# A change to a kernel

A Trainium2 kernel in Tile. Each change is traced through the code before it is run; then its result is given, and at the end why.

## The inputs

From the reference program:

~~~python
D_MODEL = 1024
BATCH = 1
SEQ = 1024
DEPTH = 1
N_META = 16
ATT_HEAD_DIM = 64
ATT_HEADS = D_MODEL // 128
ATT_WIDTH = ATT_HEADS * ATT_HEAD_DIM
Q_BLOCK = 128
SSM_WIDTH = D_MODEL // 2
SSM_GROUP_CH = 16
SSM_GROUPS = SSM_WIDTH // SSM_GROUP_CH
SSM_STATE = 64
DT_MIN = 0.001
DT_MAX = 0.1
IN_COLS = 3 * ATT_WIDTH + SSM_WIDTH + 2 * D_MODEL
MOE_GROUPS = 4
EXPERTS_PER_GROUP = 8
N_EXPERTS = MOE_GROUPS * EXPERTS_PER_GROUP
INNER_TOP_K = 2
EXPERT_FF = D_MODEL // 2
MOE_BLOCK = 128
RMS_EPS = 1e-6
NEG_BIG = -1e30
kernel_name = "hybrid_stickbreak_s5_hmoe_block"
_drawn_inputs = setup_inputs
def setup_inputs(seed: int = 0) -> dict:
    key = jax.random.key(seed)
    ks = jax.random.split(key, 32)
    nrm = jax.random.normal
    f32 = jnp.float32
    D, G, P, C, S = D_MODEL, SSM_GROUPS, SSM_STATE, SSM_GROUP_CH, SSM_WIDTH
    lam_im0 = math.pi * jnp.arange(P, dtype=f32)
    return {
        "x": nrm(ks[0], (BATCH, SEQ, D), f32),
        "meta_tokens": nrm(ks[1], (N_META, D), f32),
        "norm_mix_g": 1.0 + 0.01 * nrm(ks[2], (DEPTH, D), f32),
        "w_in": nrm(ks[3], (DEPTH, D, IN_COLS), f32) * D ** -0.5,
        "ssm_lambda_re": -0.5 + 0.01 * nrm(ks[4], (DEPTH, G, P), f32),
        "ssm_lambda_im": lam_im0 + 0.01 * nrm(ks[5], (DEPTH, G, P), f32),
        "ssm_log_dt": jax.random.uniform(ks[6], (DEPTH, G), f32, math.log(DT_MIN), math.log(DT_MAX)),
        "ssm_b_re": nrm(ks[7], (DEPTH, G, P, C), f32) * (2 * C) ** -0.5,
        "ssm_b_im": nrm(ks[8], (DEPTH, G, P, C), f32) * (2 * C) ** -0.5,
        "ssm_c_re": nrm(ks[9], (DEPTH, G, C, P), f32) * P ** -0.5,
        "ssm_c_im": nrm(ks[10], (DEPTH, G, C, P), f32) * P ** -0.5,
        "ssm_d": nrm(ks[11], (DEPTH, S), f32),
        "ssm_glu_w": nrm(ks[12], (DEPTH, S, S), f32) * S ** -0.5,
        "ssm_glu_b": 0.01 * nrm(ks[13], (DEPTH, S), f32),
        "w_branch_attn": nrm(ks[14], (DEPTH, ATT_WIDTH, D), f32) * ATT_WIDTH ** -0.5,
        "w_branch_ssm": nrm(ks[15], (DEPTH, S, D), f32) * S ** -0.5,
        "w_out": nrm(ks[16], (DEPTH, D, D), f32) * D ** -0.5,
        "norm_ffn_g": 1.0 + 0.01 * nrm(ks[17], (DEPTH, D), f32),
        "router_group_w": nrm(ks[18], (DEPTH, D, MOE_GROUPS), f32) * D ** -0.5,
        "router_group_b": 0.01 * nrm(ks[19], (DEPTH, MOE_GROUPS), f32),
        "router_expert_w": nrm(ks[20], (DEPTH, D, N_EXPERTS), f32) * D ** -0.5,
        "router_expert_b": 0.01 * nrm(ks[21], (DEPTH, N_EXPERTS), f32),
        "expert_w1": nrm(ks[22], (DEPTH, N_EXPERTS, D, EXPERT_FF), f32) * D ** -0.5,
        "expert_w3": nrm(ks[23], (DEPTH, N_EXPERTS, D, EXPERT_FF), f32) * D ** -0.5,
        "expert_w2": nrm(ks[24], (DEPTH, N_EXPERTS, EXPERT_FF, D), f32) * EXPERT_FF ** -0.5,
        "norm_final_g": 1.0 + 0.01 * nrm(ks[25], (D,), f32),
    }
def setup_inputs(seed=0):
    import zlib
    import numpy as np
    out = dict(_drawn_inputs(seed))
    spreads = {}
    factors = {'meta_tokens': 4.266,
     'norm_mix_g': 3.888,
     'ssm_lambda_re': 8.0,
     'ssm_glu_b': 7.956,
     'norm_ffn_g': 2.861,
     'router_group_b': 3.491,
     'router_expert_b': 4.307,
     'norm_final_g': 5.606}
    for name, (base, spread) in spreads.items():
        noise = np.random.default_rng([zlib.crc32(name.encode()), seed]).standard_normal(out[name].shape)
        drawn = base * np.exp(spread * noise) if base else spread * noise
        out[name] = jnp.asarray(drawn.astype(out[name].dtype))
    for name, factor in factors.items():
        out[name] = (out[name] * factor).astype(out[name].dtype)
    return out
~~~

## The kernel

This version passes the check below. Parts that the changes do not touch are left out, as marked.

~~~python
import math
from itertools import chain, islice
from contextlib import ExitStack
import numpy as np
import concourse.bass as bass
import concourse.tile as tile
from concourse import mybir
from concourse._compat import with_exitstack
from concourse.masks import make_identity
F32 = mybir.dt.float32
F32R = mybir.dt.float32r
BF = mybir.dt.bfloat16
# ... lines 13 to 15 left out
OP = mybir.AluOpType
PSUM = bass.MemoryType.PSUM
DRAM = bass.MemoryType.DRAM
D = 1024
S = 1024
NM = 16
L = S + NM
NT = S // 128
KD = D // 128
HD = 64
G = 32
CH = 16
T = 8
NCH = L // T
NE = 32
FF = 512
EPS = 1e-6
BIG = 1.0e30
RN = 12582912.0
OOB = 1 << 24
SSM_STEPS = 24
WA, WB = 20, 28
# ... lines 38 to 44 stand in the diff
CHV = ((0, 272), (272, 656), (656, 1040))
CH2 = ((NM, NM + 512), (NM + 512, L))
def _f(ap):
    return ap.bitcast(F32)
def weave(main, fill, n_main, n_fill):
    done = 0
    for k in range(n_main):
        next(main, None)
        while done * n_main < (k + 1) * n_fill:
            next(fill, None)
            done += 1
def drain(*gens):
    for g in gens:
        for _ in g:
            pass
@with_exitstack
def tile_block(ctx, tc, i, out):
    nc = tc.nc
    V, A, P = nc.vector, nc.scalar, nc.gpsimd
    def pool(c, name, bufs=1, side=None, **kw):
        return c.enter_context(tc.tile_pool(name=name, bufs=bufs, side=side, reuse_waits="tile", **kw))
    def bcast(src, n):
        return bass.AP(tensor=src.tensor, offset=src.offset, ap=[[0, 128], [1, n]])
    con = pool(ctx, "con")
    dr = pool(ctx, "dr", space=DRAM)
    ident = con.tile([128, 128], F32, name="ident")
    make_identity(nc, ident)
# ... lines 72 to 77 stand in the diff
    tab_d = dr.tile([1024, NE * 4], I32, name="tab_d")
    ye_d = dr.tile([2 * S, D], F32, name="ye_d")
    def split(h, l, src, heng=None, leng=None):
        a = (A if heng is None else heng).copy(h, src)
        return a.ins, (V if leng is None else leng).tensor_sub(l, src, _f(h)).ins
    def rstd(p, r, ss, part=None):
        n, w = ss.shape
        a = p.tile([128, w], F32, name=f"rs_a{w}")[:n]
        b = p.tile([128, w], F32, name=f"rs_b{w}")[:n]
        t = p.tile([128, w], I32, name=f"rs_t{w}")[:n]
        V.tensor_scalar(a, ss, 1.0 / D, EPS if part is None else part, op0=OP.mult, op1=OP.add)
        V.tensor_scalar(t, a.bitcast(I32), 1, None, op0=OP.logical_shift_right)
        V.tensor_scalar(r.bitcast(I32), t, -1.0, 1597463007.0, op0=OP.mult, op1=OP.add)
        V.tensor_scalar(a, a, -0.5, None, op0=OP.mult)
        for _ in range(3):
# ... lines 93 to 99 left out
    def scale(other, dst, x, r, g):
        if other:
            A.activation(dst, x, AF.Copy, scale=r)
            P.tensor_mul(dst, dst, g)
        else:
            V.scalar_tensor_tensor(dst, x, r, g, op0=OP.mult, op1=OP.mult)
    def mm3(ps, wh, wl, xh, xl, first, last):
        nc.tensor.matmul(ps, lhsT=wh, rhs=xh, start=first, stop=False)
        nc.tensor.matmul(ps, lhsT=wh, rhs=xl, start=False, stop=False)
        nc.tensor.matmul(ps, lhsT=wl, rhs=xh, start=False, stop=last)
    with ExitStack() as ca:
        ps = pool(ca, "ps", space=PSUM)
        cw = ExitStack()
        wp = pool(cw, "wp", side="right")
        def load_w(srcs, pl=wp, bufs=2):
            r = wp.tile([128, 8, 128], F32, name="wr", bufs=2)
            k0 = 0
            for s in srcs:
                n = s.shape[1]
                nc.sync.dma_start(r[:, k0:k0 + n, :], s)
                k0 += n
            h = pl.tile([128, 8, 128], F32R, name="wh", bufs=bufs)
            l = pl.tile([128, 8, 128], F32R, name="wl", bufs=bufs)
            split(h[:, :k0], l[:, :k0], r[:, :k0])
            return h, l
# ... lines 125 to 131 stand in the diff
            gp = pool(cx, "gp", bufs=2, side="right")
            def proj(col, chunks, evac):
                h, l = load_w([win[:, :, col:col + 128]])
                for n0, n1 in chunks:
                    t = ps.tile([128, 512], F32, name="mm", bufs=2)
                    for k in range(KD):
                        mm3(t[:, :n1 - n0], h[:, k, :], l[:, k, :], xh[:, k, n0:n1], xl[:, k, n0:n1], k == 0, k == KD - 1)
                    evac(t, n0, n1)
                    yield
            def gates(ms):
                for m in ms:
                    def ev_g(t, n0, n1):
                        gt = gp.tile([128, 512], F32, name="gt")
                        A.activation(gt, t, AF.Sigmoid)
                        nc.sync.dma_start(gate_d[m * 128:m * 128 + 128, n0 - NM:n1 - NM], gt)
                    yield from proj(2048 + m * 128, CH2, ev_g)
            gen = gates(range(16))
            with ExitStack() as c2:
                par = pool(c2, "par")
                with ExitStack() as c1:
                    p = pool(c1, "n1", bufs=2)
                    g = p.tile([128, D], F32, name="g", bufs=1)
                    def norms(lu, mark):
# ... lines 155 to 158 left out
                        tp = ps.tile([128, 512], F32, name="qk", bufs=2)
                        for _ in range(WA):
                            nc.tensor.matmul(tp, lhsT=z[:, :128], rhs=z, start=True, stop=True)
                        V.memset(ss, 1.0)
                        for g_, (t0, t1) in enumerate(NG):
                            xs = {}
                            for t in range(t0, t1):
                                n = 128 if t else NM
                                x = xs[t] = p.tile([128, D], F32, name="x", bufs=XB)
                                nc.sync.dma_start(x[:n], i["x"][(t - 1) * 128:t * 128, :] if t else i["meta"])
                                if t == GT:
                                    nc.sync.dma_start(g, bcast(i["norm_mix_g"], D))
                                sq = p.tile([128, D], BF, name="sq", bufs=1)
                                A.activation(sq[:n], x[:n], AF.Square, accum_out=ss[:n, t:t + 1])
                            drain(islice(lu, NL[g_]))
                            rstd(p, r[:, t0:t1], ss[:, t0:t1])
                            for t in range(t0, t1):
                                n, c0 = (128, NM + (t - 1) * 128) if t else (NM, 0)
                                xn = p.tile([128, D], F32, name="xn", bufs=2)
                                scale(NS[t], xn[:n], xs[t][:n], r[:n, t:t + 1], g[:n])
                                for hf in range(2):
                                    tp = ps.tile([128, 4, 128], F32, name="tr", bufs=3)
                                    for q in range(4):
                                        k = hf * 4 + q
                                        nc.tensor.transpose(tp[:, q, :n], xn[:n, k * 128:k * 128 + 128], ident[:n, :n])
                                    ks = slice(hf * 4, hf * 4 + 4)
                                    A.copy(xh[:, ks, c0:c0 + n], tp[:, :, :n])
                                    mark.append(V.tensor_sub(xl[:, ks, c0:c0 + n], tp[:, :, :n],
                                                             _f(xh[:, ks, c0:c0 + n])).ins)
                        yield
                    def load_u():
                        for b in range(4):
                            U.append(load_w([win[:, :, 1536 + b * 128:1664 + b * 128]], p, UB))
                            ut.append(p.tile([128, T, NCH], F32, name="ut", bufs=4))
                            yield
                    def ssm_in():
                        for n0, n1 in CHV:
                            for b in range(4):
                                t = ps.tile([128, 512], F32, name="mm", bufs=2)
                                for k in range(KD):
                                    mm3(t[:, :n1 - n0], U[b][0][:, k, :], U[b][1][:, k, :], xh[:, k, n0:n1], xl[:, k, n0:n1],
                                        k == 0, k == KD - 1)
                                A.copy(ut[b][:, :, n0 // T:n1 // T], t[:, :n1 - n0].rearrange("p (c t) -> p t c", t=T))
                                if n1 == L:
                                    nc.sync.dma_start(u_d[b * 128:b * 128 + 128], ut[b])
                                yield
# ... lines 205 to 207 left out
                    drain(norms(lu, mark))
                    sp_ = ssm_prep(tc, par, i, bcast, prep)
                    si = ssm_in()
                    for _ in range(PRE):
                        next(si)
                    with tc.issue_after(mark[-1]):
                        drain(sp_)
                    drain(si)
                with ExitStack() as c1:
                    sm = ssm(tc, pool(c1, "ssm"), ps, ident, u_d, y_d, prep)
                    weave(sm, gen, SSM_STEPS, SF)
                    drain(sm)
            P.memset(ei, OOB)
            nc.sync.dma_start(tab_d.rearrange("(a p) w -> p a w", p=128), ei[:, None, :].to_broadcast([128, 8, 128]))
# ... lines 222 to 259 stand in the diff
            M = [[mp.tile([128, 4, 512], F32R, name=n, bufs=b).rearrange("p a (b c) -> p (a b) c", b=2) for _ in range(2)]
                 for n, b in MQ]
            wop = [pool(ctx, "wo0"), None]
            wo = i["w_out"].rearrange("(k p) c -> p k c", p=128)
            W = [None, None]
            def load_wo(hf):
                W[hf] = []
                for q in range(4):
                    if hf:
                        hl = [wop[1].tile([128, 2, 512], F32R, name="w1", bufs=8) for _ in range(2)]
                    else:
                        if q % 2 == 0:
                            pg = [wop[0].tile([128, 4, 512], F32R, name="w", bufs=4) for _ in range(2)]
                        hl = [x[:, q % 2 * 2:q % 2 * 2 + 2] for x in pg]
                    W[hf] += [[x[:, k] for x in hl] for k in range(2)]
                    r = wp.tile([128, 2, 512], F32, name="wr", bufs=2)
# ... lines 276 to 306 stand in the diff
                if m >= 2:
                    next(w0, None)
            c5.close()
            wop[1] = pool(ctx, "wo1")
            drain(load_wo(1))
            cw.close()
            rp = pool(ctx, "raw", side="right")
            rt = out_proj(tc, c4, pool, ps, i, ident, M, W, h2_d, hg_d, tab_d, rstd, bcast, con, con3, ei)
    moe(tc, ctx, pool, i, ident, rt, ye_d, tab_d, h2_d, hg_d, split, con, out, rp, mp, *wop, scale)
def ssm_prep(tc, p, i, bcast, out):
    nc = tc.nc
    V, A, P = nc.vector, nc.scalar, nc.gpsimd
    def W(name, shape=(128, G), dt=F32, bufs=1):
# ... lines 320 to 324 left out
    sg, nsg = W("sgn", (128, 1)), W("nsgn", (128, 1))
    V.memset(sg[0:64], 1.0)
    V.memset(sg[64:128], -1.0)
    V.tensor_scalar(nsg, sg, -1.0, None, op0=OP.mult)
    def rnd(o, x, scale):
        V.tensor_scalar(o, x, scale, RN, op0=OP.mult, op1=OP.add)
        V.tensor_scalar(o, o, -RN, None, op0=OP.add)
    def exp(o, x):
# ... lines 333 to 340 left out
        V.tensor_scalar(a, a, 1.0, None, op0=OP.add)
        V.tensor_scalar(k, k, 127.0, 8388608.0, op0=OP.add, op1=OP.mult)
        V.tensor_copy(e, k)
        V.tensor_mul(o, a, _f(e))
    dt, th, z, mag = W("dt"), W("th"), W("z"), W("mag")
    exp(dt, ld)
    yield
# ... lines 348 to 350 left out
    yield
# ... lines 352 to 364 left out
    V.scalar_tensor_tensor(s, s, 1.0, q, op0=OP.add, op1=OP.mult)
# ... lines 366 to 368 left out
    V.tensor_scalar(c, c, 1.0, None, op0=OP.add)
# ... lines 370 to 375 left out
    yield
    Lr, Li = W("Lr", (128, T + 1, G)), W("Li", (128, T + 1, G))
# ... lines 378 to 381 left out
    BA, BB = (W(n, (128, G, CH)) for n in ("BA", "BB"))
    t1, t2 = (BB.rearrange("p g c -> p (g c)")[:, n * 4 * G:(n + 1) * 4 * G].rearrange("p (a g) -> p a g", a=4) for n in range(2))
    n = 1
    while n < T:
# ... lines 386 to 399 left out
    wr, wi, wt = W("wr"), W("wi"), W("wt")
    for _ in range(3):
        V.tensor_mul(wt, s, s)
        V.tensor_mul(wr, c, c)
        V.tensor_mul(wi, c, s)
        V.tensor_sub(c, wr, wt)
        V.tensor_scalar(s, wi, 2.0, None, op0=OP.mult)
    f1, f2 = BA[:, :, 0:8], BA[:, :, 8:16]
    def powers(nm, top, r1, i1):
        R, I = W(nm + "r", (128, G, top + 1)), W(nm + "i", (128, G, top + 1))
# ... lines 410 to 428 left out
    yield
# ... lines 430 to 448 left out
    yield
    X, X2, C1, C2, u1 = (W(n, (128, G, CH)) for n in ("X", "X2", "C1", "C2", "u1"))
    for x, x2, src in ((X, X2, i["b"]), (C1, C2, i["c"])):
        nc.sync.dma_start(x, src)
        nc.sync.dma_start(x2[0:64], src[64:128])
        nc.sync.dma_start(x2[64:128], src[0:64])
# ... lines 455 to 458 left out
    V.tensor_scalar(X2, X2, nsg, None, op0=OP.mult)
# ... lines 460 to 465 left out
    V.tensor_scalar(C1, C1, sg, None, op0=OP.mult)
    V.tensor_scalar(C2, C2, -1.0, None, op0=OP.mult)
    out.update(pa=pa, pb=pb, Lr=Lr, Li=Li, d8=d8, BA=BA, BB=BB, C1=C1, C2=C2, sg=sg, nsg=nsg, dd=dd)
def ssm(tc, p, ps, ident, u_d, y_d, prep):
    nc = tc.nc
    V, A, P = nc.vector, nc.scalar, nc.gpsimd
    pa, pb, Lr, Li, d8, BA, BB, C1, C2, sg, nsg, dd = (
        prep[n] for n in ("pa", "pb", "Lr", "Li", "d8", "BA", "BB", "C1", "C2", "sg", "nsg", "dd"))
    def W(name, shape=(128, G), dt=F32, bufs=1):
# ... lines 475 to 479 left out
    for blk in range(4):
        gs = slice(8 * blk, 8 * blk + 8)
# ... lines 482 to 488 left out
        yield
# ... lines 490 to 498 left out
        yield
        GT, tmp, ET = W("GT", (128, 8, T + 1, CH), bufs=2), W("tmp", (128, 8, T + 1, CH)), W("ET", (128, 8, T, CH))
        V.tensor_mul(GT, bj(C1, T + 1), lj(Lr, T + 1))
        V.tensor_mul(tmp, bj(C2, T + 1), lj(Li, T + 1))
        V.tensor_add(GT, GT, tmp)
        V.tensor_mul(ET, bj(BA, T), lj(Lr, T, True))
        V.tensor_mul(tmp[:, :, :T], bj(BB, T), lj(Li, T, True))
        V.tensor_add(ET, ET, tmp[:, :, :T])
        yield
        E = W("E", (128, 8, 128), bufs=2)
        for g0 in (0, 4):
            tp = ps.tile([128, 4, 128], F32, name="tr", bufs=3)
            for g in range(4):
                nc.tensor.transpose(tp[:, g], ET[:, g0 + g].rearrange("p a b -> p (a b)"), ident)
            A.copy(E[:, g0:g0 + 4], tp)
        KP = W("KP", (CH, 8, 128))
        for g0 in (0, 4):
            tp = ps.tile([128, 4, 128], F32, name="tr", bufs=3)
            for g in range(4):
                nc.tensor.matmul(tp[:CH, g], lhsT=BA[:, 8 * blk + g0 + g], rhs=GT[:, g0 + g, 0:T].rearrange("p a b -> p (a b)"),
                                 start=True, stop=True)
            A.copy(KP[:, g0:g0 + 4], tp[:CH])
        dg = W("dg", (CH, 8, CH))
        V.tensor_mul(dg, dd[:, gs, None].to_broadcast([CH, 8, CH]), ident[:CH, None, :CH].to_broadcast([CH, 8, CH]))
        V.tensor_add(KP[:, :, 0:CH], KP[:, :, 0:CH], dg)
        M = Ms[blk % 2]
        for ti in range(T):
            nc.sync.dma_start(M[ti * CH:ti * CH + CH, :, CH * ti:], KP[:, :, :128 - CH * ti])
        yield
        U = W("U", (128, 8, NCH), bufs=2)
        for ti in range(T):
            nc.sync.dma_start(U[ti * CH:ti * CH + CH],
                                bass.AP(tensor=u_d.tensor, offset=u_d.offset + blk * 128 * L + ti * NCH,
                                        ap=[[L, CH], [CH * L, 8], [1, NCH]]))
        R, m, St = W("R", (128, 8, N)), W("mm_", (128, 8, N)), W("St", (128, 8, N))
        for g0, g1 in ((0, 3), (3, 6), (6, 8)):
            bp = ps.tile([128, 3, N], F32, name="qk", bufs=2)
# ... lines 536 to 541 left out
        V.scalar_tensor_tensor(R, m, sg, R, op0=OP.mult, op1=OP.add)
        yield
# ... lines 544 to 549 left out
        V.scalar_tensor_tensor(R, m, nsg, R, op0=OP.mult, op1=OP.add)
        yield
        Y = W("Y", (128, 8, 128), bufs=1)
        for h in range(2):
            yp = ps.tile([128, 512], F32, name="qk", bufs=2).rearrange("p (a b) -> p a b", a=4)
            for g in range(4):
                gg = h * 4 + g
                nc.tensor.matmul(yp[:, g], lhsT=GT[:, gg, 1:T + 1].rearrange("p a b -> p (a b)"), rhs=R[:, gg, 1:N],
                                 start=True, stop=False)
                nc.tensor.matmul(yp[:, g], lhsT=M[:, gg], rhs=U[:, gg, 2:NCH], start=False, stop=True)
            qq = W("qq", (128, 4, 128))
            A.activation(qq, yp, AF.Square)
            V.tensor_scalar(qq, qq, 0.044715, 1.0, op0=OP.mult, op1=OP.add)
            V.tensor_mul(qq, qq, yp)
            A.activation(qq, qq, AF.Sigmoid, scale=2 * math.sqrt(2 / math.pi))
            V.tensor_mul(Y[:, h * 4:h * 4 + 4], qq, yp)
# ... lines 566 to 572 stand in the diff
    yl = p.tile([128, 4, S], F32R, name="yl", bufs=1)
    yd = y_d.rearrange("f t c -> f (t c)")
    def load(k, q):
        y = p.tile([128, 512], F32, name="y", bufs=2)
        nc.sync.dma_start(y, yd[k * 128:k * 128 + 128, q * 512:q * 512 + 512])
        return y
    for k in range(4):
        for q in range(2):
            c = slice(q * 512, q * 512 + 512)
            split(yh[:, k, c], yl[:, k, c], load(k, q))
    yield
    wg = i["glu_w"].rearrange("(k p) c -> p k c", p=128)
# ... lines 585 to 600 stand in the diff
    V, A, P = nc.vector, nc.scalar, nc.gpsimd
# ... lines 602 to 608 stand in the diff
                a, b = slice(64 * e, 64 * e + 64), slice(64 - 64 * e, 128 - 64 * e)
                A.copy(qs[e][a, m:m + n], t[a, :n])
                V.tensor_sub(qs[e][b, m:m + n], t[a, :n], _f(qs[e][a, m:m + n]))
        def ev_k(t, n0, n1):
            n = n1 - n0
            for e in range(2):
# ... lines 615 to 623 stand in the diff
            tp = ps.tile([128, 4, 2, HD], F32, name="tr", bufs=3)
            k0 = max(n0 - NM, 0) // 128
            m = (n1 - NM) // 128 - k0
            for kt in range(k0, k0 + m):
                c0 = NM + kt * 128 - n0
# ... lines 629 to 634 stand in the diff
            V.tensor_sub(Vt[:, k0:k0 + m, :, 1, :], tp[:, :m], _f(Vt[:, k0:k0 + m, :, 0, :]))
# ... lines 636 to 648 stand in the diff
                    W = NM + 128 * (qi + 1)
                    be = p.tile([128, L], F32, name="be", bufs=4)
                    pr = p.tile([128, L], F32, name="pr", bufs=2)
                    nch = (W + 511) // 512
                    step = -(-W // nch // 8) * 8
                    for c0 in range(0, W, step):
                        c1 = min(W, c0 + step)
# ... lines 656 to 666 stand in the diff
                    wts.append(be)
                yield
                po = ps.tile([128, 512], F32, name="pv", bufs=1)[:, :256]
                q1 = 2 * j + 1
                items = [(8, 2)] + [(kt, 2) for kt in range(q1)] + [(q1, 1)]
                for b0 in range(0, len(items), 2):
                    blk = items[b0:b0 + 2]
                    tp = ps.tile([128, 2, 2, 128], F32, name="tr", bufs=3)
                    wh = p.tile([128, 2, 2, 128], F32R, name="wth", bufs=3)
                    wl = p.tile([128, 2, 2, 128], F32R, name="wtl", bufs=3)
                    for s, (kt, nq) in enumerate(blk):
                        n = 128 if kt < 8 else NM
                        c0 = NM + kt * 128 if kt < 8 else 0
                        for q in range(2 - nq, 2):
                            nc.tensor.transpose(tp[:n, s, q], wts[q][:, c0:c0 + n], ident)
                    reg = [(128 if kt < 8 else NM, s, 2 - nq) for s, (kt, nq) in enumerate(blk)]
                    if len(reg) == 2 and reg[0][0] == 128 and reg[1][2] == 0:
                        reg = [(128, slice(0, 2), slice(0, 2))]
# ... lines 685 to 713 stand in the diff
    V, A, P = nc.vector, nc.scalar, nc.gpsimd
    p = pool(c4, "op", bufs=2)
    tri = con.tile([128, 128], BF, name="tri")
    ones = con.tile([128, 128], BF, name="ones")
    V.memset(ones, 1.0)
    P.affine_select(out=tri, in_=ones, pattern=[[1, 128]], base=0, channel_multiplier=-1, compare_op=OP.is_gt, fill=0.0)
    ie = con.tile([128, NE], F32, name="ie")
    P.iota(ie, pattern=[[1, NE]], base=0, channel_multiplier=0, allow_small_or_imprecise_dtypes=True)
    eg = con.tile([128, 4, 8], F32, name="eg")
    P.iota(eg, pattern=[[1, 4], [0, 8]], base=0, channel_multiplier=0, allow_small_or_imprecise_dtypes=True)
    tokf = con.tile([128, NT], F32, name="tokf")
    P.iota(tokf, pattern=[[128, NT]], base=0, channel_multiplier=1, allow_small_or_imprecise_dtypes=True)
    pay = con.tile([128, NT, 2, 4], I32, name="pay")
    P.iota(pay, pattern=[[128, NT], [0, 2], [0, 4]], base=0, channel_multiplier=1)
# ... lines 728 to 737 left out
    g2 = p.tile([128, D], F32, name="g2", bufs=1)
    nc.scalar.dma_start(g2, bcast(i["norm_ffn_g"], D))
    OH = con.tile([128, NT, NE], BF, name="OH")
    srow = _f(ei)
    P.iota(srow, pattern=[[NE, 128]], base=0, channel_multiplier=0, allow_small_or_imprecise_dtypes=True)
    num = p.tile([128, NT, 2], F32, name="num", bufs=1)
    P.iota(num[:, :, 0:1], pattern=[[0, NT], [0, 1]], base=0, channel_multiplier=1, allow_small_or_imprecise_dtypes=True)
    P.iota(num[:, :, 1:2], pattern=[[128, NT], [0, 1]], base=-2048, channel_multiplier=0, allow_small_or_imprecise_dtypes=True)
# ... lines 746 to 752 left out
    for t in range(NT):
        ts = slice(t * 128, t * 128 + 128)
        h2 = p.tile([128, D], F32, name="h2")
        hg = p.tile([128, KD, 128], F32, name="hg", bufs=1)
        xl.append(nc.sync.dma_start(h2, i["x"][ts, :]).ins)
        c = slice(t % 2 * 128, t % 2 * 128 + 128)
# ... lines 759 to 762 left out
        parts = ((0, 512), (512, 1024)) if t < NT - 1 else CL
        for n, (c0, c1) in enumerate(parts):
            cs, w, hf = slice(c0, c1), c1 - c0, c0 // 512
            wc = slice(c0 - hf * 512, c1 - hf * 512)
            o = ps.tile([128, 512], F32, name="mm", bufs=2)[:, :w]
# ... lines 768 to 775 left out
            P.tensor_mul(hg[:, :, c0 // KD:c1 // KD], *(x[:, cs].rearrange("p (q k) -> p k q", k=KD) for x in (h2, g2)))
            tp = ps.tile([128, 4, 128], F32, name="tr", bufs=3)
            hT = p.tile([128, 4, 128], F32, name="hT", bufs=2)
            for k in range(w // 128):
                nc.tensor.transpose(tp[:, k], h2[:, c0 + k * 128:c0 + k * 128 + 128], ident)
            A.copy(hT[:, :w // 128], tp[:, :w // 128])
            for k in range(w // 128):
                nc.tensor.matmul(lp[:, :36], lhsT=hT[:, k], rhs=rw[:, c0 // 128 + k], start=(c0 + k == 0), stop=(c0 + k * 128 + 128 == D))
            if c1 < D:
                V.tensor_scalar(ss[:, n:n + 1], ss[:, n:n + 1], 1.0 / D, ss[:, n - 1:n] if n else EPS, op0=OP.mult, op1=OP.add)
        rstd(p, r, ss[:, n:n + 1], ss[:, n - 1:n])
        put, hold, mm = route(nc, tc, p, ps, t, lp, r, rb, lgs[t % 2], ie, eg, tri, ones, OH, tokf, pay, tab_d, puts, srow, nb, acc, idx, rows[:, t])
# ... lines 788 to 793 left out
    lp = ps.tile([128, 512], F32, name="qk", bufs=2)
    for t in range(NT):
        nc.tensor.matmul(lp[:, :NE], lhsT=ones, rhs=OH[:, t], start=(t == 0), stop=(t == NT - 1))
    with tc.issue_after(mm):
        for _ in range(WB):
# ... lines 799 to 806 left out
        V.tensor_scalar(ov, ov, RN, None, op0=OP.add)
        V.tensor_scalar(ov, ov, -RN, 0.0, op0=OP.add, op1=OP.max)
        V.tensor_tensor_scan(cum, one, ov, 0.0, op0=OP.mult, op1=OP.add)
# ... lines 810 to 818 left out
def route(nc, tc, p, ps, t, lp, r, rb, lg, ie, eg, tri, ones, OH, tokf, pay, tab_d, puts, srow, nb, acc, idx, di):
    V, A, P = nc.vector, nc.scalar, nc.gpsimd
# ... lines 821 to 824 left out
    gl, el = lg[:, 32:40], lg[:, 0:32]
# ... lines 826 to 829 left out
    V.max(mg, gl)
    V.max_index(ng, mg, gl)
# ... lines 832 to 840 left out
    rp = ps.tile([128, 512], F32, name="qk", bufs=2)
# ... lines 842 to 844 left out
    V.tensor_scalar(c[:, 3:4], c[:, 1:2], c[:, 2:3], float(S), op0=OP.is_gt, op1=OP.mult)
    V.tensor_scalar(pay[:, t, 0, 1:2], c[:, 3:4], tokf[:, t:t + 1], None, op0=OP.add)
    V.tensor_scalar(c[:, 3:4], c[:, 3:4], -1.0, float(S), op0=OP.mult, op1=OP.add)
    V.tensor_scalar(pay[:, t, 1, 1:2], c[:, 3:4], tokf[:, t:t + 1], None, op0=OP.add)
    dl, sa, sb = w("dl", 5), w("sa", 5), w("sb", 5)
    V.tensor_scalar(dl[:, :4], gl[:, :4], mg[:, 0:1], None, op0=OP.subtract)
    V.tensor_sub(dl[:, 4:5], me[:, 1:2], me[:, 0:1])
    A.activation(sa, dl, AF.Sigmoid)
    A.activation(sb, dl, AF.Sigmoid, scale=-1.0)
# ... lines 854 to 857 left out
    for k in range(2):
        V.tensor_copy(_f(pay[:, t, k, 3:4]), r)
    V.tensor_mul(_f(pay[:, t, 0, 2:3]), sb[:, 4:5], d)
    V.tensor_mul(_f(pay[:, t, 1, 2:3]), sa[:, 4:5], d)
# ... lines 862 to 864 left out
        V.scalar_tensor_tensor(cd, pf, 0.0, oh, op0=OP.add, op1=OP.mult, accum_out=df[:, k:k + 1])
# ... lines 866 to 869 left out
    for k in range(2):
        mm = nc.tensor.matmul(rp[:, NE:NE + 1], lhsT=slot, rhs=nb[:, t, k:k + 1], start=(k == 0), stop=(k == 1)).ins
    hold = V.tensor_add(idx if t == NT - 1 else acc, rp[:, NE:NE + 1], acc).ins
    rows = tab_d.rearrange("s (e w) -> (s e) w", w=4)
    def put():
        for k in range(2):
            q = P.indirect_dma_start(out=rows, out_offset=bass.IndirectOffsetOnAxis(ap=di[:, k:k + 1], axis=0),
                                     in_=pay[:, t, k], in_offset=None)
            for other in puts:
                tc.declare_no_dep(q.ins, other, reason="every token and expert has a row of its own")
            puts.append(q.ins)
    return put, hold, mm
def moe(tc, ctx, pool, i, ident, rt, ye_d, tab_d, h2_d, hg_d, split, con, out, rp, mp, wop, wop1, scale):
    nc = tc.nc
    V, A, P = nc.vector, nc.scalar, nc.gpsimd
# ... lines 885 to 892 left out
    with ExitStack() as c:
        ps = pool(c, "psb", space=PSUM)
        p = pool(c, "ex", bufs=2)
        rowr = [wop1.tile([128, 2, 512], F32R, name="w1", bufs=8) for _ in range(8)]
        row = [_f(x).rearrange("p a b -> p (a b)") for x in rowr]
        hh, hl = (rowr[7][:, n].rearrange("p (a b) -> p a b", a=4) for n in range(2))
        xg, ss = row[:XG], p.tile([128, FF], F32, name="mid", bufs=1)
        ys = lambda e: row[XG + (e - NE + LAST) % YB]
# ... lines 901 to 904 left out
        src = []
        num = {}
        def add(key, ap, shape):
            num[key] = len(src)
            src.append((ap, shape))
        for e in range(NE + 1):
# ... lines 911 to 914 left out
            for u in range(2):
                if e:
                    add((e - 1, u, 2), w2[e - 1, :, u * 2:u * 2 + 2, :], [128, 2, D])
# ... lines 918 to 920 left out
        def page(pl, nm, b, shape, r=False):
            t = pl.tile([128, 4, FF], F32R, name=nm, bufs=b)
            return view(t if r else _f(t), shape)
# ... lines 924 to 926 left out
        def load(n):
            if n < len(src) and n not in raws:
                raws[n] = ring(n, src[n][1])
                nc.sync.dma_start(raws[n], src[n][0])
        def unit(n):
            if n not in units:
                load(n)
                pl, nm, b = (mp, "ms", 2) if len(units) % 3 == 2 else (wop, "w", 4)
# ... lines 935 to 952 left out
        def xt(e):
# ... lines 954 to 956 left out
            for q in range(2):
                tp = ps.tile([128, 4, 128], F32, name="tr", bufs=2)
# ... lines 959 to 966 left out
        parts = []
# ... lines 968 to 997 left out
        def ht():
            tp = ps.tile([128, 4, 128], F32, name="tr", bufs=2)
# ... lines 1000 to 1002 left out
        def down(e):
# ... lines 1004 to 1019 left out
            if e >= NE - LAST:
                yh, yl = last[e] = [wop1.tile([128, 2, 512], F32R, name="w1", bufs=8).rearrange("p a b -> p (a b)") for _ in range(2)]
# ... lines 1022 to 1029 left out
        def ahead(e):
            for n in range(num[e, 0, 0], len(src)):
                load(n)
        def places():
            at = ring(len(src), [128, 2, D])
# ... lines 1035 to 1054 left out
        for e in range(NE):
# ... lines 1056 to 1059 left out
            if e == NE - 1:
                ahead(e)
                hot, at = places()
                res = tiles(len(src) + 2, h2_d, 0)
            drain(g)
# ... lines 1065 to 1104 left out
        for t in range(NT):
# ... lines 1106 to 1108 left out
            with tc.issue_after(pace[t - LAG]) if t >= LAG else ExitStack():
                for n in range(2):
                    cs = slice(n * 512, n * 512 + 512)
                    nm, b = (("a1", "a3")[n], 2) if t % 3 < 2 else (f"o{n}", 1)
# ... lines 1113 to 1127 left out
def more_blocks(tc, c, pool, pe, big, ps, i, ident, rt, nov, hg_d, ye_d, tab_d):
    nc = tc.nc
    V, A, P = nc.vector, nc.scalar, nc.gpsimd
    IO = bass.IndirectOffsetOnAxis
    with ExitStack() as c:
# ... lines 1133 to 1136 left out
        P.iota(pid, pattern=[[0, 1]], base=0, channel_multiplier=1, allow_small_or_imprecise_dtypes=True)
        row = p.tile([128, 8], F32, name="row")
        P.iota(row, pattern=[[1, 8]], base=0, channel_multiplier=8, allow_small_or_imprecise_dtypes=True)
        row2 = p.tile([128, 4], F32, name="row2")
        P.iota(row2, pattern=[[1, 4]], base=0, channel_multiplier=4, allow_small_or_imprecise_dtypes=True)
        with tc.For_i(0, nov, 1):
# ... lines 1143 to 1167 left out
            for q in range(2):
                tp = ps.tile([128, 4, 128], F32, name="tr", bufs=2)
# ... lines 1170 to 1184 left out
            tp = ps.tile([128, 4, 128], F32, name="tr", bufs=2)
# ... lines 1186 to 1245 left out
~~~

## The check

Each version is built for the chip and then run in the instruction-level simulator with its race detector on. The run must end, and the outputs must be finite and agree with the reference within bounds. A version can fail by a data race, a semaphore race, a deadlock, NaN or inf, wrong values, a read of memory that it has not written, or a refusal by the build. The simulator fills memory that was never written with NaN and refuses most reads of bytes that still belong to an earlier tile. Tile gives a tile its slot at its first write; tiles of one tag take their slots in the order in which the code first writes them, while other ready work may be reordered; a deadlock over slots is found when the kernel is built.

## Change 1, to the kernel above

~~~diff
--- before.py
+++ after.py
@@ -38,7 +38,8 @@
 NS = 0, 1, 0, 0, 1, 0, 0, 1, 0
 NG, NL, GT, XB = ((0, 3), (3, 6), (6, 9)), (2, 2, 0), 2, 6
 CL = (0, 512), (512, 768), (768, 1024)
-SF, MF, GP = 21, 3, (3, 3, 2)
+SF, GP, GL = 21, (1, 3, 3), 4
+AHEAD = 2
 MQ = tuple((n, {'m': 6, 'ms': 2}[n]) for n in ('m', 'm', 'ms', 'm'))
 MR = 6
 CH3 = ((0, 352), (352, 696), (696, 1040))
@@ -72,6 +73,7 @@
     u_d = dr.tile([512, T, NCH], F32, name="u_d")
     y_d = dr.tile([512, T, 128], F32, name="y_d")
     attn_d = dr.tile([512, S], F32, name="attn_d")
+    s_d = dr.tile([512, S], F32, name="s_d")
     gate_d = dr.tile([2 * D, S], F32, name="gate_d")
     h2_d = dr.tile([S, D], F32, name="h2_d")
     hg_d = dr.tile([S, D], F32, name="hg_d")
@@ -125,7 +127,8 @@
         win = i["w_in"].rearrange("(k p) c -> p k c", p=128)
         gb = con.tile([128, 4], F32, name="glb")
         ei = con.tile([128, 128], I32, name="ei")
-        with ExitStack() as cx:
+        cx = ExitStack()
+        if True:
             xp = pool(cx, "xp", side="right")
             xh = xp.tile([128, KD, L], F32R, name="xh")
             xl = xp.tile([128, KD, L], F32R, name="xl")
@@ -222,38 +225,70 @@
             con = pool(ctx, "con2")
             c3 = ExitStack()
             ap = pool(c3, "att", bufs=2)
-            aq = [None, pool(c3, "aq1", bufs=2)]
-            cq = ExitStack()
-            aq[0] = pool(cq, "aq0", bufs=2)
+            aq = [pool(c3, "aq0", bufs=2), None]
+            cg = ExitStack()
+            nc.sync.dma_start(gb, i["glu_b"])
+            gl = glu(tc, pool(cg, "glu", bufs=2, side="right"), ps, i, load_w, mm3, split, gb, y_d, s_d)
             st = {}
-            drain(islice(gen, MF), att_proj(tc, ap, aq[0], ps, proj, ident, 0, st))
+            pr0 = att_proj(tc, ap, aq[0], ps, proj, ident, 0, st)
+            drain(islice(pr0, 4))
+            next(gl)
+            drain(pr0)
+            def ahead():
+                yield from gl
+                cg.close()
+                aq[1] = pool(c3, "aq1", bufs=2)
+                yield from att_proj(tc, ap, aq[1], ps, proj, ident, 1, st)
             for hp in range(3):
                 pair = att_pair(tc, ap, ps, ident, hp, st, attn_d)
-                fill = chain(att_proj(tc, ap, aq[(hp + 1) % 2], ps, proj, ident, hp + 1, st), islice(gen, GP[hp]))
-                weave(pair, fill, 16, 8 + GP[hp])
+                nx = ahead() if hp == 0 else att_proj(tc, ap, aq[(hp + 1) % 2], ps, proj, ident, hp + 1, st)
+                fill = chain(nx, islice(gen, GP[hp]))
+                weave(pair, fill, 16, 8 + GP[hp] + (8 if hp == 0 else 0))
                 drain(fill, pair)
             dst = []
             pair = att_pair(tc, ap, ps, ident, 3, st, attn_d, dst)
-            next(pair)
+            weave(pair, gen, 7, GL)
             drain(gen)
-            cq.close()
+            cx.close()
         with ExitStack() as c4:
             c5 = ExitStack()
             p = pool(c5, "br", side="right")
             ah, al, sh, sl = (p.tile([128, 4, S], F32R, name=n) for n in ("ah", "al", "sh", "sl"))
-            with ExitStack() as c6:
-                nc.sync.dma_start(gb, i["glu_b"])
-                at = pool(c6, "glu", bufs=2, side="right")
-                gl = glu(tc, at, ps, i, load_w, mm3, split, gb, y_d, sh, sl)
-                def loads():
-                    for k in range(3):
-                        a = wp.tile([128, 2, 512], F32, name="wr", bufs=2)
-                        nc.sync.dma_start(a, attn_d[k * 128:k * 128 + 128])
-                        split(ah[:, k], al[:, k], a.rearrange("p a b -> p (a b)"))
-                        yield
-                dst += ah, al
-                weave(pair, chain(gl, loads()), 16, 18)
-                drain(pair, gl)
+            pg = pool(c5, "gat", side="right", bufs=2)
+            wa = i["w_branch_attn"].rearrange("(k p) c -> p k c", p=128)
+            wb = i["w_branch_ssm"].rearrange("(k p) c -> p k c", p=128)
+            wu, parts = {}, {}
+            def load_s(src, h_, l_, k, n):
+                a = wp.tile([128, 2, 512], F32, name="wr", bufs=2)[:n]
+                nc.sync.dma_start(a, src[k * 128:k * 128 + n])
+                split(h_[:n, k], l_[:n, k], a.rearrange("p a b -> p (a b)"))
+            def ssm_part(m, nm):
+                wu[m] = load_w([wb[:, :, m * 128:m * 128 + 128], wa[:, :, m * 128:m * 128 + 128]])
+                h, l = wu[m]
+                for q in range(2):
+                    c = slice(q * 512, q * 512 + 512)
+                    g_ = parts[m, q] = pg.tile([128, 512], F32, name="gb", bufs=2 + 2 * AHEAD)
+                    nc.sync.dma_start(g_, gate_d[D + m * 128:D + m * 128 + 128, c])
+                    t = ps.tile([128, 512], F32, name=nm, bufs=2)
+                    for k in range(4):
+                        mm3(t, h[:, k, :], l[:, k, :], sh[:, k, c], sl[:, k, c], k == 0, k == 3)
+                    V.tensor_mul(g_, g_, t)
+                    yield
+            def early():
+                for k in range(4):
+                    load_s(s_d, sh, sl, k, 128)
+                    yield
+                for m in range(AHEAD):
+                    yield from ssm_part(m, "mm")
+                for k in range(3):
+                    load_s(attn_d, ah, al, k, 128)
+                    yield
+                load_s(attn_d, ah, al, 3, 64)
+                yield
+            dst += ah, al
+            fill = early()
+            weave(pair, fill, 9, 8 + 2 * AHEAD)
+            drain(pair, fill)
             c3.close()
             con3 = pool(ctx, "con3")
             mp = pool(ctx, "mp")
@@ -276,31 +311,20 @@
                     nc.sync.dma_start(r, wo[:, 2 * q:2 * q + 2, hf * 512:hf * 512 + 512])
                     split(*hl, r)
                     yield
-            wa = i["w_branch_attn"].rearrange("(k p) c -> p k c", p=128)
-            wb = i["w_branch_ssm"].rearrange("(k p) c -> p k c", p=128)
             w0 = load_wo(0)
-            p = pool(c5, "gat", side="right", bufs=2)
             for m in range(KD):
-                h, l = load_w([wb[:, :, m * 128:m * 128 + 128], wa[:, :, m * 128:m * 128 + 128]])
-                T2 = []
+                if m >= AHEAD:
+                    drain(ssm_part(m, "qk"))
+                h, l = wu[m]
                 for q in range(2):
                     c = slice(q * 512, q * 512 + 512)
-                    t = ps.tile([128, 512], F32, name="qk", bufs=2)
-                    for k in range(4):
-                        mm3(t, h[:, k, :], l[:, k, :], sh[:, k, c], sl[:, k, c], k == 0, k == 3)
-                    T2.append(t)
-                for q in range(2):
-                    c = slice(q * 512, q * 512 + 512)
-                    ga = p.tile([128, 512], F32, name="ga")
-                    gb = p.tile([128, 512], F32, name="gb")
-                    nc.sync.dma_start(gb, gate_d[D + m * 128:D + m * 128 + 128, c])
+                    ga, g_ = pg.tile([128, 512], F32, name="ga"), parts[m, q]
                     nc.sync.dma_start(ga, gate_d[m * 128:m * 128 + 128, c])
-                    V.tensor_mul(gb, gb, T2[q])
                     t = ps.tile([128, 512], F32, name="mm", bufs=2)
                     for k in range(4):
                         mm3(t, h[:, 4 + k, :], l[:, 4 + k, :], ah[:, k, c], al[:, k, c], k == 0, k == 3)
                     V.tensor_mul(ga, ga, t)
-                    P.tensor_add(ga, ga, gb)
+                    P.tensor_add(ga, ga, g_)
                     for r in range(2):
                         mh, ml = M[2 * q + r]
                         split(mh[:, m], ml[:, m], ga[:, r * 256:r * 256 + 256])
@@ -566,7 +590,7 @@
         for ti in range(T):
             nc.sync.dma_start(bass.AP(tensor=y_d.tensor, offset=y_d.offset + blk * 128 * S + ti * 128,
                                         ap=[[S, CH], [CH * S, 8], [1, 128]]), Y[ti * CH:ti * CH + CH])
-def glu(tc, p, ps, i, load_w, mm3, split, gb, y_d, sh, sl):
+def glu(tc, p, ps, i, load_w, mm3, split, gb, y_d, s_d):
     nc = tc.nc
     V, A, P = nc.vector, nc.scalar, nc.gpsimd
     yh = p.tile([128, 4, S], F32R, name="yh", bufs=1)
@@ -585,16 +609,16 @@
     for m in range(4):
         h, l = load_w([wg[:, :, m * 128:m * 128 + 128]])
         for q in range(2):
-            y = load(m, q)
+            y = p.tile([128, 512], F32, name="y", bufs=2).rearrange("p (t c) -> p t c", t=T)
+            nc.sync.dma_start(y, y_d[m * 128:m * 128 + 128, :, q * 64:q * 64 + 64])
             t = ps.tile([128, 512], F32, name="mm", bufs=2)
-            c = slice(q * 512, q * 512 + 512)
+            y4 = [x.rearrange("p k (t c) -> p k t c", t=T)[:, :, :, q * 64:q * 64 + 64] for x in (yh, yl)]
             for k in range(4):
-                mm3(t, h[:, k, :], l[:, k, :], yh[:, k, c], yl[:, k, c], k == 0, k == 3)
-            sg = p.tile([128, 512], F32, name="sg", bufs=1)
-            A.activation(sg, t, AF.Sigmoid, bias=gb[:, m:m + 1])
-            V.tensor_mul(sg, sg, y)
-            h_, l_ = (x[:, m].rearrange("p (c t) -> p t c", t=T)[:, q * 4:q * 4 + 4, :] for x in (sh, sl))
-            split(h_, l_, sg.rearrange("p (t c) -> p t c", t=4))
+                mm3(t, h[:, k, :], l[:, k, :], y4[0][:, k], y4[1][:, k], k == 0, k == 3)
+            sg = p.tile([128, 64, T], F32, name="sg", bufs=2)
+            A.activation(sg, t.rearrange("p (t c) -> p c t", t=T), AF.Sigmoid, bias=gb[:, m:m + 1])
+            V.tensor_mul(sg, sg, y.rearrange("p t c -> p c t"))
+            nc.sync.dma_start(s_d[m * 128:m * 128 + 128, q * 512:q * 512 + 512], sg.rearrange("p c t -> p (c t)"))
             yield
 def att_proj(tc, p, pq, ps, proj, ident, hp, st):
     nc = tc.nc
@@ -602,7 +626,7 @@
     if True:
         qs = [pq.tile([128, S], F32R, name="qs", bufs=2) for _ in range(2)]
         k1 = [pq.tile([128, L], F32R, name="kh", bufs=2) for _ in range(2)]
-        k2 = [pq.tile([128, L], F32R, name="kl", bufs=2) for _ in range(2)]
+        k2 = pq.tile([128, L], F32R, name="kl", bufs=1)
         def ev_q(t, n0, n1):
             n, m = n1 - n0, n0 - NM
             for e in range(2):
@@ -615,9 +639,10 @@
                 a, b = slice(64 * e, 64 * e + 64), slice(64 - 64 * e, 128 - 64 * e)
                 A.copy(k1[e][a, n0:n1], t[a, :n])
                 A.copy(k1[e][b, n0:n1], t[a, :n])
-                V.tensor_sub(k2[e][a, n0:n1], t[a, :n], _f(k1[e][a, n0:n1]))
-                V.tensor_sub(k2[e][b, n0:n1], t[a, :n], _f(k1[e][a, n0:n1]))
+                V.tensor_sub(k2[a, n0:n1], t[a, :n], _f(k1[e][a, n0:n1]))
         Vt = pq.tile([128, 9, 2, 2, HD], F32R, name="V", bufs=1)
+        if hp == 3:
+            Vf = _f(Vt).rearrange("p a b c d -> p (a b c d)")[:, :9 * 128].rearrange("p (a b d) -> p a b d", a=9, b=2)
         def ev_v(t, n0, n1):
             vf = p.tile([128, 384], F32, name="vf")
             A.copy(vf[:, :n1 - n0], t[:, :n1 - n0])
@@ -629,6 +654,12 @@
                 nc.tensor.transpose(tp[:, kt - k0].rearrange("p a b -> p (a b)"), vf[:, c0:c0 + 128], ident)
             if n0 == 0:
                 nc.tensor.transpose(tp[:NM, 3].rearrange("p a b -> p (a b)"), vf[:, :NM], ident)
+            if hp == 3:
+                A.copy(Vf[:, k0:k0 + m], tp[:, :m])
+                if n0 == 0:
+                    A.copy(Vf[:NM, 8:9], tp[:NM, 3:4])
+                return
+            if n0 == 0:
                 A.copy(Vt[:NM, 8:9, :, 0, :], tp[:NM, 3:4])
                 V.tensor_sub(Vt[:NM, 8:9, :, 1, :], tp[:NM, 3:4], _f(Vt[:NM, 8:9, :, 0, :]))
             A.copy(Vt[:, k0:k0 + m, :, 0, :], tp[:, :m])
@@ -636,13 +667,14 @@
         yield from proj(hp * 128, CH2, ev_q)
         yield from proj(512 + hp * 128, CH3, ev_k)
         yield from proj(1024 + hp * 128, CHV, ev_v)
-        st[hp] = qs, k1, k2, Vt
+        st[hp] = qs, k1, k2, Vf if hp == 3 else Vt
 def att_pair(tc, p, ps, ident, hp, st, attn_d, dst=None):
     nc = tc.nc
     V, A, P = nc.vector, nc.scalar, nc.gpsimd
     qs, k1, k2, Vt = st[hp]
     if True:
         for e in range(2):
+            own = slice(64 * e, 64 * e + 64)
             for j in range(4):
                 wts = []
                 for qi in (2 * j, 2 * j + 1):
@@ -656,11 +688,12 @@
                         z = ps.tile([128, 512], F32, name="qk", bufs=2)
                         q = qs[e][:, qi * 128:qi * 128 + 128]
                         nc.tensor.matmul(z[:, :c1 - c0], lhsT=q, rhs=k1[e][:, c0:c1], start=True, stop=False)
-                        nc.tensor.matmul(z[:, :c1 - c0], lhsT=q, rhs=k2[e][:, c0:c1], start=False, stop=True)
+                        nc.tensor.matmul(z[:, :c1 - c0], lhsT=q[own], rhs=k2[own, c0:c1], start=False, stop=True)
+                        A.activation(pr[:, c0:c1], z[:, :c1 - c0], AF.Sigmoid, scale=-HD ** -0.5)
                         A.activation(be[:, c0:c1], z[:, :c1 - c0], AF.Sigmoid, scale=HD ** -0.5)
-                    P.affine_select(out=be[:, W - 128:W], in_=be[:, W - 128:W], pattern=[[-1, 128]], base=0,
-                                    channel_multiplier=1, compare_op=OP.is_gt, fill=0.0)
-                    V.tensor_scalar(pr[:, :W], be[:, :W], -1.0, 1.0, op0=OP.mult, op1=OP.add)
+                    for w, fill in ((pr, 1.0), (be, 0.0)):
+                        P.affine_select(out=w[:, W - 128:W], in_=w[:, W - 128:W], pattern=[[-1, 128]], base=0,
+                                        channel_multiplier=1, compare_op=OP.is_gt, fill=fill)
                     rv = pr[:, :W][:, ::-1]
                     V.tensor_tensor_scan(rv, rv, rv, 1.0, op0=OP.mult, op1=OP.bypass)
                     P.tensor_mul(be[:, :W - 1], be[:, :W - 1], pr[:, 1:W])
@@ -685,29 +718,36 @@
                     else:
                         reg = [(n, slice(s, s + 1), slice(a, 2)) for n, s, a in reg]
                     for n, s, q in reg:
+                        if dst is not None:
+                            A.copy(_f(wh[:n, s, q]), tp[:n, s, q])
+                            continue
                         A.copy(wh[:n, s, q], tp[:n, s, q])
                         V.tensor_sub(wl[:n, s, q], tp[:n, s, q], _f(wh[:n, s, q]))
                     for s, (kt, nq) in enumerate(blk):
                         n = 128 if kt < 8 else NM
+                        if dst is not None:
+                            nc.tensor.matmul(po[:, (2 - nq) * 128:256], lhsT=Vt[:n, kt].rearrange("p a b -> p (a b)"),
+                                             rhs=_f(wh[:n, s, 2 - nq:2]).rearrange("p a b -> p (a b)"),
+                                             start=(b0 + s == 0), stop=(b0 + s == len(items) - 1), skip_group_check=True)
+                            continue
                         for r, t in enumerate((wh, wl)):
                             nc.tensor.matmul(po[:, (2 - nq) * 128:256], lhsT=Vt[:n, kt, e].rearrange("p a b -> p (a b)"),
                                              rhs=t[:n, s, 2 - nq:2].rearrange("p a b -> p (a b)"),
                                              start=(b0 + s == 0 and r == 0), stop=(b0 + s == len(items) - 1 and r == 1),
                                              skip_group_check=True)
-                c = slice(j * 256, j * 256 + 256)
-                if dst is None:
-                    ao = p.tile([64, 256], F32, name="ao")
-                    A.copy(ao, po[64:128, :])
-                    V.tensor_add(ao, po[0:64, :], ao)
-                    nc.sync.dma_start(attn_d[(2 * hp + e) * 64:(2 * hp + e) * 64 + 64, c], ao)
+                c, row = slice(j * 256, j * 256 + 256), (2 * hp + e) * 64
+                if dst:
+                    ah, al = dst
+                    A.copy(ah[own, hp, c], po[own])
+                    V.tensor_sub(al[own, hp, c], po[own], _f(ah[own, hp, c]))
                 else:
-                    ah, al = dst
-                    r, o = slice(64 * e, 64 * e + 64), slice(64 - 64 * e, 128 - 64 * e)
-                    ao = p.tile([128, 256], F32, name="ao2", bufs=1)
-                    A.copy(ao[o], po[64:128, :])
-                    V.tensor_add(ao[o], po[0:64, :], ao[o])
-                    A.copy(ah[r, hp, c], ao[o])
-                    V.tensor_sub(al[r, hp, c], ao[o], _f(ah[r, hp, c]))
+                    ao = p.tile([128, 256], F32, name="ao")[own if dst is not None else slice(0, 64)]
+                    if dst is None:
+                        A.copy(ao, po[64:128, :])
+                        V.tensor_add(ao, po[0:64, :], ao)
+                    else:
+                        A.copy(ao, po[own])
+                    nc.sync.dma_start(attn_d[row:row + 64, c], ao)
                 yield
 def out_proj(tc, c4, pool, ps, i, ident, M, W, h2_d, hg_d, tab_d, rstd, bcast, con, con3, ei):
     nc = tc.nc
~~~

### Trace

1. The hunks in order.
 - Constants: `SF, GP, GL = 21, (1, 3, 3), 4`, `AHEAD = 2`; `MF` goes.
 - DRAM: new `s_d` [512, S].
 - `cx` becomes a hand-closed stack holding `xp` and `gp`.
 - Attention driver: `aq0` opens in `c3`, `aq1` later, `glu` runs under pair 0, and gates run under pair 3.
 - Branch stage: `load_s`, `ssm_part`, `early`; tags `wr`, `wh`, `wl`, `gb` (6 slots), `ga`; PSUM tags `mm`, `qk`.
 - `glu`: column order by chunk halves, result to `s_d`.
 - `att_proj`: one `kl` tile, a plain fp32 `Vf` for `hp == 3`.
 - `att_pair`: half-partition low product, second sigmoid for `pr`, fp32 value product when `dst is not None`, output through `dst` or `attn_d`.

2. Gate counts. `gates(range(16))` over the two chunks of `CH2` yields 32 times. `SF` takes 21, `GP` takes 1+3+3 = 7, `GL` takes 4, for 32 in all. `drain(gen)` would take any remainder, and it comes before `cx.close()`, so every gate tile is stored to `gate_d` while `gp` is open. Closed.

3. Pool order. The right side holds `wp`, `xp`, `gp`, `glu`. `cg.close()` inside `ahead` removes the top one, after `yield from gl`. `cx.close()` then removes `gp` and `xp`, and `br` and `gat` go above `wp`. On the left, `aq1` opens above `aq0`, both in `c3`, which closes before `con3`. The nesting holds.

4. Space in the branch stage, per partition.
 - Right: `wp` 6 x 4096 = 24576; `br` 4 x 16384 = 65536; `gat` 6 x 2048 + 2 x 2048 = 16384. Sum 106496.
 - `att`: `be` 16640, `pr` 8320, `vf` 3072, `wth` 6144, `wtl` 6144, `ao` 2048 = 42368.
 - Each `aq`: `qs` 8192, `kh` 8320, `kl` 4160, `V` 9216 = 29888, twice 59776.
 - none
 - The printed `con` and `con2` tiles add about 2.6 KiB, giving roughly 211264. Some tiles of `out_proj` stand in left-out lines, so the total cannot be finished; nothing printed exceeds the limit.
 - Under pair 0: 24576 + 66560 + 4096 + 40960 (`glu`) + 42368 + 29888 = 208448, with the same remark.

5. `glu` indices. `yh[:, k]` holds position t*128+c. `y4` takes t = 0..7 and c = q*64..q*64+63, so the 512 moving columns are t-major. The sigmoid reads `t.rearrange("p (t c) -> p c t", t=T)` and writes `sg` as [64, 8]; the product takes `y` in the same order. The store at column q*512 puts chunk c, step t at (q*64+c)*8+t, the token order. The moving operand [128, 8, 64] has 512 elements, as the output has; the builder's view of the differing ranks is not printed. `next(gl)` takes the first of 9 yields, leaving 8, so pair 0 has 8 + 8 + 1 = 17 fills, equal to `8 + GP[hp] + 8`. Closed.

6. `att_proj` and the low product. `k1[e]` holds the high key in both halves and `qs[e]` holds high and low query halves. `q[own]` with `k2[own, c0:c1]` is high query times low key on 64 partitions starting at 0 or 64, on both operands. Only the low-low term disappears. All rows of `k2` are written by the two trips of `e`. Closed.

7. `pr`. It is sigmoid(-z), filled with 1.0 where `be` is filled with 0.0, hence 1 - `be` everywhere. Both fills are on SBUF, legal for GpSimd.

8. `Vf`. The view covers 9*128 floats of the tile, written for kt 0..7 and for `Vf[:NM, 8:9]`. The product reads `Vt[:n, kt]` with n = NM at kt 8. Both heads land in `po`'s 128 partitions and `po[own]` selects one. Closed.

9. Weight slots. `early` loads `wu[0]` and `wu[1]`, filling both slots of `wh` and `wl`. `load_s` takes only `wr`. At m = 2 the load needs the slot of `wu[0]`, whose last readers were issued at m = 0. `gb` holds four tiles, then six at m = 2; at m = 3 those of m = 0 have been read by `P.tensor_add(ga, ga, g_)`. No slot cycle.

10. Question: does every byte that `load_s` reads have a writer? `s_d`: 4 x 2 stores cover all 512 rows and 1024 columns. `attn_d` rows 0..383: pairs 0..2 store every j, because `dst is None` there. Rows 384..447, read by `load_s(attn_d, ah, al, 3, 64)`, belong to pair 3, e = 0: `row = (2 * 3 + 0) * 64 = 384`. That load takes all 1024 columns.

11. Pair 3 by hand. `att_pair` yields twice per j: once after both score tiles, once after the output. Advances 1 and 2 end j = 0, advances 3 and 4 j = 1, advances 5 and 6 j = 2. Advance 7 stops at the first yield of j = 3, before `po` is formed. `weave(pair, gen, 7, GL)` makes exactly 7 advances. With `dst` still empty, `if dst:` is false and the stores to `attn_d` cover j = 0, 1, 2, columns 0..767.

12. Then `dst += ah, al` extends the same list object the generator holds. `weave(pair, fill, 9, 8 + 2 * AHEAD)` begins with `next(main, None)`, advance 8: the output of e = 0, j = 3. Now `if dst:` is true, so it goes to `ah[0:64, 3, 768:1024]` and `al`, with no store to `attn_d`. Advances 9 to 16 are e = 1 and go to partitions 64..127.

13. Can another line write `attn_d[384:448, 768:1024]`? The only store to it is in the `else` branch at the end of `att_pair`, and pairs 0..2 stop at row 383. No printed line does.

14. When is the region read? `early` yields 4 + 4 + 3 + 1 = 12 times, and the load for k = 3 is the twelfth, after advance 16. It reads columns 0..1023 of rows 384..447; the last 256 have never been written. Its `split` then overwrites the correct `ah[0:64, 3, 768:1024]` put there by advance 8. Dependency tracking orders these two writes but cannot supply the missing store. The simulator's fill makes those bytes NaN.

15. Spread: every `ssm`/attention product `mm3(t, h[:, 4 + k, :], ..., ah[:, k, c], ...)` with k = 3 and q = 1 contracts over these partitions.

16. Weighing. Space and the mixed-rank operand in step 5 are open but show no printed contradiction. The missing quarter row in steps 11 to 14 is certain on every schedule, since Python order alone decides it. It is a read of bytes never written in an otherwise written DRAM tile. Since such memory is filled with NaN, the expected symptom is NaN, with a report as an unwritten read the near alternative.

Verdict before the run: it produces NaN or inf (chance of passing: 4 in 100).

### Result

The version produced NaN or inf.

~~~text
NonfiniteError: attn_d_67 has 16384 nan elements, 25%
~~~

## Trying a fix

Steps 11 to 14 found it. `attn_d_67` is the load of rows 384..447, 64 x 1024 = 65536 elements; its 16384 NaN are 64 x 256, or 25%, the columns 768..1023 never stored. Choosing the output by head keeps the 7 and 9 advances and mends every `e = 0` output.

~~~diff
--- before.py
+++ after.py
@@ -737,5 +737,5 @@
                                              skip_group_check=True)
                 c, row = slice(j * 256, j * 256 + 256), (2 * hp + e) * 64
-                if dst:
+                if dst and e:
                     ah, al = dst
                     A.copy(ah[own, hp, c], po[own])
~~~

Advance 8 has `e = 0`, so it now stores columns 768..1023 of rows 384..447, and `early` reads them after advance 16. All `e = 1` outputs come after `dst += ah, al` and fill partitions 64..127. No tile or pool is added, only one more use of `ao`. The failing run reached simulation, so its space fitted. The remaining risk is a hidden fault in the branch stage, or the bounds on the values. Chance of passing: 85 in 100.

The patched version passed the check.

The run confirms the cure: the last e = 0 output now has its store to `attn_d`, and nothing later in the check failed. The patched version was not run on a chip. It gives up one direct write to `ah` and `al`, which now goes through DRAM as the other e = 0 outputs do; both advance counts stay. No other printed place needs mending. The e = 1 outputs still need `dst` filled before advance 10. One wording of the try is loose: `attn_d_67` names the DRAM tile, and the load is what reads it; the 25% fits the 65536 elements of that load, not the 524288 of the whole tile.

## Why change 1 failed

The rule comes from the check: unwritten memory is NaN, and a DRAM tile has contents only where a store was issued. In the kernel before the change, the only advance before `dst += ah, al` was `next(pair)`, so every output of pair 3 went to `ah` and `al`, and only rows up to 383 were read back.

A chip would be harmed (not run): stale DRAM contents would be loaded over the correct `ah` and `al` values.

The trace in hindsight. The forecast was right, by the true cause. Steps 11 and 12 decided it, and steps 10, 13 and 14 closed it. One phrase of step 16 is false: `attn_d` is not otherwise written, since rows 448 to 511 (pair 3, e = 1) get no store either; no printed line reads them, so the verdict does not change. Step 15's products were not reached; the report names the `attn_d` buffer. Step 4's total leaned on left-out lines, and step 5 left the mixed-rank operand open. The failing build already ran as far as the report, and the patched version, unchanged in both places, passed, which settles these two.

To carry over. When a generator switches its output between a DRAM scratch buffer and on-chip tiles by a list filled between advances, count its yields to find which outputs precede the switch, and compare them with every row and column the later load reads.
